# A change to a kernel

A Trainium2 kernel in raw Bass for eight cores. Each change is traced through the code before it is run; then its result is given, and at the end why.

## The inputs

From the reference program:

~~~python
D_MODEL = 1024
BATCH = 16
SEQ = 2048
DEPTH = 2
MEM_TOKENS = 256
HEAD_DIM = 64
MIX_WIDTH = D_MODEL
MLA_WIDTH = MIX_WIDTH // 2
MEM_WIDTH = MIX_WIDTH // 4
CONV_CH = MIX_WIDTH - MLA_WIDTH - MEM_WIDTH
N_MLA_HEADS = MLA_WIDTH // HEAD_DIM
N_MEM_HEADS = MEM_WIDTH // HEAD_DIM
QK_NOPE_DIM = 64
QK_ROPE_DIM = 32
QK_HEAD_DIM = QK_NOPE_DIM + QK_ROPE_DIM
V_HEAD_DIM = HEAD_DIM
Q_LORA_RANK = D_MODEL // 4
KV_LORA_RANK = D_MODEL // 8
CONV_K = 3
IN_SPLITS = (Q_LORA_RANK, KV_LORA_RANK, QK_ROPE_DIM, MEM_WIDTH, CONV_CH, CONV_CH, CONV_CH)
IN_PROJ_WIDTH = sum(IN_SPLITS)
D_FF = 2816
N_EXPERTS = 8
TOP_K = 2
EXPERT_FF = D_FF // TOP_K
N_DENSE = (DEPTH + 1) // 2
N_MOE = DEPTH // 2
Q_BLOCK = 128
ROPE_THETA = 10000.0
EPS = 1e-6
kernel_name = 'hybrid_mla_mem_shortconv_moe'
def setup_inputs(seed: int = 0) -> dict:
    key = jax.random.key(seed)
    ks = jax.random.split(key, 24)
    f32 = jnp.float32
    def nrm(k, shape, fan_in):
        return jax.random.normal(k, shape, f32) * (fan_in ** -0.5)
    def gain(k, shape):
        return 1.0 + 0.02 * jax.random.normal(k, shape, f32)
    L = DEPTH
    return {
        'x': jax.random.normal(ks[0], (BATCH, SEQ, D_MODEL), f32),
        'mem': jax.random.normal(ks[1], (BATCH, MEM_TOKENS, D_MODEL), f32),
        'g_mix': gain(ks[2], (L, D_MODEL)),
        'w_in': nrm(ks[3], (L, D_MODEL, IN_PROJ_WIDTH), D_MODEL),
        'g_q_lat': gain(ks[4], (L, Q_LORA_RANK)),
        'w_q_up': nrm(ks[5], (L, Q_LORA_RANK, N_MLA_HEADS * QK_HEAD_DIM), Q_LORA_RANK),
        'g_kv_lat': gain(ks[6], (L, KV_LORA_RANK)),
        'w_kv_up': nrm(ks[7], (L, KV_LORA_RANK, N_MLA_HEADS * (QK_NOPE_DIM + V_HEAD_DIM)), KV_LORA_RANK),
        'g_q_mla': gain(ks[8], (L, QK_HEAD_DIM)),
        'g_k_mla': gain(ks[9], (L, QK_HEAD_DIM)),
        'g_mem': gain(ks[10], (L, D_MODEL)),
        'w_mem_kv': nrm(ks[11], (L, D_MODEL, 2 * MEM_WIDTH), D_MODEL),
        'g_q_mem': gain(ks[12], (L, HEAD_DIM)),
        'g_k_mem': gain(ks[13], (L, HEAD_DIM)),
        'conv_w': nrm(ks[14], (L, CONV_K, CONV_CH), CONV_K),
        'g_out': gain(ks[15], (L, MIX_WIDTH)),
        'w_out': nrm(ks[16], (L, MIX_WIDTH, D_MODEL), MIX_WIDTH),
        'g_ffn': gain(ks[17], (L, D_MODEL)),
        'w_dense_gu': nrm(ks[18], (N_DENSE, D_MODEL, 2 * D_FF), D_MODEL),
        'w_dense_down': nrm(ks[19], (N_DENSE, D_FF, D_MODEL), D_FF),
        'w_router': nrm(ks[20], (N_MOE, D_MODEL, N_EXPERTS), D_MODEL),
        'w_expert_gu': nrm(ks[21], (N_MOE, N_EXPERTS, D_MODEL, 2 * EXPERT_FF), D_MODEL),
        'w_expert_down': nrm(ks[22], (N_MOE, N_EXPERTS, EXPERT_FF, D_MODEL), EXPERT_FF),
    }
~~~

## The kernel

This version passes the check below. Parts that the changes do not touch are left out, as marked.

~~~python
import math
import numpy as np
import concourse.bass as bass
import concourse.mybir as mybir
from concourse.bass_utils import run_bass_kernel_spmd
F32 = mybir.dt.float32
BF16 = mybir.dt.bfloat16
I32 = mybir.dt.int32
U32 = mybir.dt.uint32
U8 = mybir.dt.uint8
ALU = mybir.AluOpType
AF = mybir.ActivationFunctionType
AX = mybir.AxisListType
NCORES = 8
SEQ_PER_CORE = 2
S = 2048
D = 1024
KC = 8
TB = 512
# ... lines 20 to 22 left out
NH = 8
# ... lines 24 to 36 left out
NTOK = SEQ_PER_CORE * S
NE = 8
EB = 256
NBLK = 2 * NTOK // EB + NE - 1
# ... lines 41 to 47 stand in the diff
class Op:
    __slots__ = ("q", "sem", "fn", "deps", "qidx", "semidx", "waits", "signal", "sigval", "clock", "inc")
class Prog:
    QUEUES = ("pe", "act", "dve", "pool", "sp")
# ... lines 52 to 60 left out
    def add(self, q, fn, reads=(), writes=(), dma=False):
        op = Op()
        op.q = q
        op.fn = fn
        op.signal = False
        op.waits = []
        deps = set()
        pk = [k for k in reads if isinstance(k, str) and k.startswith("ps")]
# ... lines 69 to 86 left out
        if dma:
            rr = self.dma_rr.get(q, 0)
            op.sem = "dma_%s_%d" % (q, rr % self.NDMA)
# ... lines 90 to 100 left out
        op.deps = deps
# ... lines 102 to 108 left out
        for _ in range(2):
# ... lines 110 to 115 left out
    def finalize(self):
        clocks = {q: {} for q in self.QUEUES}
        for op in self.ops:
            clk = clocks[op.q]
            need = {}
            for d in op.deps:
# ... lines 122 to 129 left out
                if cur is None or cur.semidx < d.semidx:
# ... lines 131 to 148 left out
    def replay(self, q, e, sems):
        for op in self.qops[q]:
            for d in op.waits:
                e.wait_ge(sems[d.sem], d.sigval)
            if op.fn is None:
                if op.signal:
                    e.nop(nofuse=True).then_inc(sems[op.sem], op.inc)
# ... lines 156 to 162 left out
    def alloc(self):
        assert self.free, "psum exhausted"
        return self.free.pop(0)
    def release(self, b):
        self.free.append(b)
class Arena:
# ... lines 169 to 174 left out
        self.off = {}
    def alloc(self, name, shape, dt, at=None):
        nbytes = int(np.prod(shape[1:])) * (2 if dt == BF16 else 4)
        nbytes = (nbytes + 63) // 64 * 64
        if at is None:
            off = self.cur
            self.cur += nbytes
        else:
            off = at
        assert off + nbytes <= self.END, ("sbuf overflow", name, off, nbytes)
        self.n += 1
        self.off[name] = off
        return self.nc.alloc_sbuf_tensor_at("%s_%d" % (name, self.n), list(shape), dt, offset=off)
def build_program(cfg=None):
    cfg = cfg or {}
    nc = bass.Bass("TRN2", target_bir_lowering=False)
    for fn, why in ((getattr(nc, "allow_low_precision", None), "bf16 matmul operands, fp32 accumulation"),
                    (getattr(nc, "allow_non_contiguous_dma", None), "weight re-layout")):
# ... lines 193 to 197 left out
    P = Prog()
    PS = PsumPool(range(3, 8))
    def din(name, shape):
        return nc.dram_tensor(name, list(shape), F32, kind="ExternalInput").ap()
# ... lines 202 to 210 left out
    wr_d = din("w_router", [1, D, 8])
    wegu_d = din("w_expert_gu_t", [NE * EFF, 2048])
    wed_d = din("w_expert_down", [NE * EFF, D])
# ... lines 214 to 226 stand in the diff
    psA = nc.alloc_psum_tensor("psA", [128, 1024], F32)
    psB = nc.alloc_psum_tensor("psB", [128, 512], F32)
    ps = [None, None, None] + [nc.alloc_psum_tensor("psb%d" % i, [128, 512], F32) for i in range(3, 8)]
    def PK(b):
        return "ps%d" % b
    A = Arena(nc)
# ... lines 233 to 237 left out
    cmask = A.alloc("cmask", [128, 128], BF16)
    identb = A.alloc("identb", [128, 128], BF16)
    onesb = A.alloc("onesb", [128, 128], BF16)
    umat = A.alloc("umat", [128, 128], BF16)
    iota8 = A.alloc("iota8", [128, 8], F32)
    base8 = A.alloc("base8", [128, 8], F32)
# ... lines 244 to 254 stand in the diff
    vmaug = [A.alloc("vmaug%d" % i, [128, 2, NMH, 65], BF16) for i in range(2)]
    PERS_END = A.cur
    w_in = A.alloc("w_in", [128, KC, WIN_COLS], BF16)
# ... lines 258 to 263 left out
    qT = [A.alloc("qT%d" % i, [96, NH, TB], BF16) for i in range(2)]
# ... lines 265 to 270 left out
    kvT = A.alloc("kvT", [128, TB], BF16)
    sql = A.alloc("sql", [128, 3, TB], BF16)
    sqr = [A.alloc("sqr%d" % i, [128, TB], BF16) for i in range(3)]
    qmt = [A.alloc("qmt%d" % i, [128, 256], BF16) for i in range(4)]
    qtk = [A.alloc("qtk%d" % i, [128, NH, 96], BF16) for i in range(2)]
    ktk = [A.alloc("ktk%d" % i, [128, NH, 96], BF16) for i in range(2)]
    qpe = [A.alloc("qpe%d" % i, [128, NH, 32], F32) for i in range(2)]
# ... lines 278 to 284 stand in the diff
    vb = A.alloc("vb", [128, 2, TB + 4], F32)
    cy = A.alloc("cy", [128, 2, TB], F32)
    ocn = [A.alloc("ocn%d" % i, [128, 2, TB], BF16) for i in range(2)]
    PTA = [A.alloc("PTA%d" % i, [128, 2 * TB], BF16) for i in range(2)]
    PTB = [A.alloc("PTB%d" % i, [128, TB], BF16) for i in range(2)]
    oev = [A.alloc("oev%d" % i, [128, TB], F32) for i in range(1)]
# ... lines 291 to 295 left out
    gBf = A.alloc("gBf", [128, D], F32)
    rtab = [A.alloc("rtab%d" % i, [128, 16, 32], BF16) for i in range(4)]
    MIX_END = A.cur
    K0 = A.off["kfT"]
    def mem_bufs(tag, base):
        tok = A.alloc("memtok" + tag, [128, D], F32, at=base)
        w = A.alloc("wmem" + tag, [128, KC, 512], BF16, at=base + 4096)
        mt = A.alloc("memT" + tag, [128, KC, MEMT], BF16, at=base + 12288)
        rs = A.alloc("mrs" + tag, [128, MEMT], F32, at=base)
        sk = A.alloc("msk" + tag, [128, MEMT], BF16, at=base + 1024)
        ss = A.alloc("mss" + tag, [128, 8], F32, at=base + 16384)
# ... lines 307 to 312 stand in the diff
    sintb = A.alloc("sintb", [128, 16, 16], F32, at=K0 + 32768 + 1024)
    gpe2 = A.alloc("gpe2", [128, 2, 64], F32, at=K0 + 32768 + 2048)
    colidx = A.alloc("colidx", [128, 128], F32, at=K0 + 32768 + 2560)
    rtab1 = [A.alloc("rtab1%d" % i, [128, 16, 32], BF16, at=K0 + 36864 + i * 1024) for i in range(4)]
    pos16 = A.alloc("pos16", [128, 16], F32, at=K0 + 24576 + 4 * 1024)
    inv16 = A.alloc("inv16", [128, 16], F32, at=K0 + 24576 + 4 * 1024 + 64)
    A.cur = PERS_END
# ... lines 320 to 331 left out
    A.cur = PERS_END
    GU = [A.alloc("GU%d" % i, [128, NJ, 2048], BF16) for i in range(2)]
    DN = [A.alloc("DN%d" % i, [128, NJ, D], BF16) for i in range(2)]
    hb = [A.alloc("hb%d" % i, [128, 2, HROW], BF16) for i in range(3)]
    hTe = [A.alloc("hTe%d" % i, [128, KC, EB], BF16) for i in range(2)]
    Ae = [A.alloc("Ae%d" % i, [128, NJ, EB], BF16) for i in range(2)]
    sse = [A.alloc("sse%d" % i, [128, EB], F32) for i in range(2)]
    ysb = [A.alloc("ysb%d" % i, [128, D], F32) for i in range(3)]
    wsel = [A.alloc("wsel%d" % i, [128, 2], F32) for i in range(2)]
    wtmp = [A.alloc("wtmp%d" % i, [128, 2, 8], F32) for i in range(2)]
    thr = A.alloc("thr", [128, 8, 16], F32)
    cge = A.alloc("cge", [128, 8, 16], F32)
    csm = A.alloc("csm", [128, 8, 8], F32)
# ... lines 345 to 350 stand in the diff
    MOE_END = A.cur
    if cfg.get("verbose"):
        print("SBUF: pers_end", PERS_END, "mix_end", MIX_END, "ffn_end", FFN_END, "moe_end", MOE_END, "limit", Arena.END)
    def MM(out, lhsT, rhs, start, stop, r, w):
        P.add("pe", lambda e: e.matmul(out, lhsT, rhs, start=start, stop=stop), r, w)
    def TR(out, in_, r, w, idn=None):
        idn = ident[:] if idn is None else idn
# ... lines 358 to 364 left out
    def ACT(out, in_, func, r, w, scale=1.0, bias=0.0, accum=None):
        cost("act", in_)
        if accum is None:
            P.add("act", lambda e: e.activation(out, in_, func, bias=bias, scale=scale), r, w)
        else:
            P.add("act", lambda e: e.activation(out, in_, func, bias=bias, scale=scale, accum_out=accum), r, w)
    def TS(out, in0, s1, s2, op0, op1, r, w, q="dve"):
        cost(q, in0)
        if op1 is None:
            P.add(q, lambda e: e.tensor_scalar(out, in0, s1, None, op0), r, w)
        else:
            P.add(q, lambda e: e.tensor_scalar(out, in0, s1, s2, op0, op1), r, w)
    def STT(out, in0, scalar, in1, op0, op1, r, w, q="dve"):
        cost(q, in0)
        P.add(q, lambda e: e.scalar_tensor_tensor(out, in0, scalar, in1, op0, op1), r, w)
    def TT(out, in0, in1, op, r, w, q="dve"):
        cost(q, in0)
        P.add(q, lambda e: e.tensor_tensor(out, in0, in1, op), r, w)
    def MEMSET(ap, val, w, q="dve"):
        P.add(q, lambda e: e.memset(ap, val), (), w)
    def CP(out, in_, r, w):
        cost("dve", in_)
        P.add("dve", lambda e: e.tensor_copy(out, in_), r, w)
    def RSUM(out, in_, r, w):
        cost("dve", in_)
        P.add("dve", lambda e: e.reduce_sum(out, in_, AX.X), r, w)
    def SCAT(out, idx, in_, r, w, add=False):
        off = bass.IndirectOffsetOnAxis(ap=idx, axis=0)
        if add:
            return P.add("pool", lambda e: e.indirect_dma_start(out=out, out_offset=off, in_=in_, in_offset=None,
                                                                compute_op=ALU.add), r, w, dma=True)
        return P.add("pool", lambda e: e.indirect_dma_start(out=out, out_offset=off, in_=in_, in_offset=None),
                     r, w, dma=True)
    nreg = [0]
    def RDMA(out, src, size, ncopy, col, r, w):
        def fn(e):
            nreg[0] += 1
            with e.register("ro%d" % nreg[0]) as rg:
                e.reg_load(rg, col)
                v = e.snap(rg, donate=True).with_bounds(min_val=0, max_val=src.shape[0] - size)
                ap = src[bass.DynSlice(v, size)].rearrange("(s p f) -> p s f", s=ncopy, p=128)
                return e.dma_start(out=out, in_=ap)
        return P.add("sp", fn, r, w, dma=True)
    def DMA(q, out, in_, r, w):
        return P.add(q, lambda e: e.dma_start(out=out, in_=in_), r, w, dma=True)
    def RSTD(out, in_ps, r, w):
        ACT(out, in_ps, AF.Ln, r, w, bias=epsc[0:out.shape[0], 0:1])
        ACT(out, out, AF.Exp, w, w, scale=-0.5)
# ... lines 413 to 421 left out
    tabops = []
    def emit_init():
        P.add("pool", lambda e: e.iota(pidx[:, 0:1], [[0, 1]], base=0, channel_multiplier=1,
                                       allow_small_or_imprecise_dtypes=True), (), ["pidx"])
        P.add("pool", lambda e: e.iota(colidx[:], [[1, 128]], base=0, channel_multiplier=0,
                                       allow_small_or_imprecise_dtypes=True), (), ["colidx"])
        P.add("pool", lambda e: e.iota(pos16[:], [[128, 16]], base=0, channel_multiplier=1,
                                       allow_small_or_imprecise_dtypes=True), (), ["pos16"])
        P.add("pool", lambda e: e.iota(iota8[:], [[1, 8]], base=0, channel_multiplier=0,
                                       allow_small_or_imprecise_dtypes=True), (), ["iota8"])
        P.add("pool", lambda e: e.iota(base8[:], [[REG * EB, 8]], base=0, channel_multiplier=0,
                                       allow_small_or_imprecise_dtypes=True), (), ["base8"])
# ... lines 434 to 440 stand in the diff
        MEMSET(onesb[:], 1.0, ["onesb"])
        MEMSET(macc[:], 0.0, ["macc"])
        MEMSET(epsc[:], EPS, ["epsc"])
        MEMSET(ones256[:], 1.0 / 256, ["ones256"])
        MEMSET(ones128[:], 1.0 / 128, ["ones128"])
        MEMSET(blk64[:], 0.0, ["blk64"])
        MEMSET(blk64[0:64, 0:64], 1.0 / 64, ["blk64"])
# ... lines 448 to 466 left out
        for l in (0, 1):
            tb, nm = (rtab, "rtab") if l == 0 else (rtab1, "rtab1")
            for qi, off in enumerate((0, 32)):
                CG, SG = tb[2 * qi], tb[2 * qi + 1]
                g0 = gpe2[:, l, off:off + 16].unsqueeze(1).to_broadcast([128, 16, 16])
                g1 = gpe2[:, l, off + 16:off + 32].unsqueeze(1).to_broadcast([128, 16, 16])
                TT(CG[:, :, 0:16], costb[:], g0, ALU.mult, ["tab", "gpe"], [(nm, 2 * qi)])
                TT(CG[:, :, 16:32], costb[:], g1, ALU.mult, ["tab", "gpe"], [(nm, 2 * qi)])
                STT(SG[:, :, 0:16], sintb[:], -1.0, g1, ALU.mult, ALU.mult, ["tab", "gpe"], [(nm, 2 * qi + 1)])
                TT(SG[:, :, 16:32], sintb[:], g0, ALU.mult, ["tab", "gpe"], [(nm, 2 * qi + 1)])
# ... lines 477 to 485 stand in the diff
            MEMSET(gx[64:96, l, 0:1], sc_mla, ["gx"])
            STT(gx[0:64, l, 0:1], gcol(l, G_Q96, 0, 64), sc_mla, gcol(l, G_K96, 0, 64), ALU.mult, ALU.mult, ["gains"],
                ["gx"])
            STT(gx[:, l, 1:2], gcol(l, G_QMEM), sc_mem, gcol(l, G_KMEM), ALU.mult, ALU.mult, ["gains"], ["gx"])
    last_act = [None]
    def emit_precast(i):
# ... lines 492 to 505 stand in the diff
    def emit_mixer_weights(l, prefetch=False):
        ex = HG_KEYS if prefetch else []
        DMA("pool", w_in[:], win_d[l].rearrange("(k p) n -> p k n", p=128), (), ["w_in"] + ex)
        DMA("pool", w_q[:], wq_d[l].rearrange("(k p) n -> p k n", p=128), (), ["w_q"] + ex)
        DMA("pool", w_kv[:], wkv_d[l], (), ["w_kv"] + ex)
        DMA("pool", w_out[:], wout_d[l].rearrange("(k p) n -> p k n", p=128), (), ["wo"] + ex)
# ... lines 512 to 577 left out
        ACT(out, out, AF.Exp, w, w, scale=-0.5)
    NT = SEQ_PER_CORE * NTB
    cnt = {"st": 0, "sqr": 0, "hr": 0, "oev": 0, "qtk": 0}
    def ring(nm, bufs):
        i = cnt[nm] % len(bufs)
        cnt[nm] += 1
        return bufs[i], (nm, i)
# ... lines 585 to 598 left out
    def xsrc(l, g, j):
        s, t = g // NTB, g % NTB
        r = t * TB + j * 128
        if l == 0:
            return x_d[s, r:r + 128, :], []
        row = s * S + r
# ... lines 605 to 613 stand in the diff
        s, t = g // NTB, g % NTB
        c0 = t * TB
        p = g % 2
        slot = g % NSL
# ... lines 618 to 620 left out
        def itA(j):
            x, xk = xuse()
            if j == 0:
                MEMSET(acz[p][:, 0:4], 0.0, [("acz", p, i) for i in range(4)])
            h, hk, R, rk = rms_rows(x, xk, gBm, "gBm", acz[p][:, j:j + 1], ("acz", p, j))
            hbuf[j] = (h, hk)
            yield
            LNEXP(R[:, 0:1], acz[p][:, j:j + 1], [("acz", p, j)], [rk])
            yield
            STT(h[:, 0:D], x[:], R[:, 0:1], gBm[:], ALU.mult, ALU.mult, [xk, rk, "gBm"], [hk])
        def itB(j):
            h, hk = hbuf[j]
            b = PS.alloc()
            for k in range(KC):
                TR(BF(b)[:, k * 128:(k + 1) * 128], h[:, k * 128:(k + 1) * 128], [hk, "identb"], [PK(b)], identb[:])
            EV(hT[:, :, j * 128:(j + 1) * 128], BF(b).rearrange("p (k t) -> p k t", k=KC), [PK(b)], [("hT", j)])
            PS.release(b)
            yield
# ... lines 639 to 804 left out
        def itN():
            b = PS.alloc()
            for cc in range(2):
                MM(ps[b][:], ones256[:], sql[:, cc, :], cc == 0, cc == 1, [("sql", cc), "ones256"], [PK(b)])
            RSTD(cu[:], ps[b][:], [PK(b)], ["cu"])
            PS.release(b)
            yield
# ... lines 812 to 818 stand in the diff
        return first, second, [itM()]
    def nop():
        return
        yield
    def out_items(l, g):
# ... lines 824 to 826 left out
        xb = {}
        lgb = {}
        def itON(j):
            if j == 0:
                MEMSET(acz[p][:, 4:16], 0.0, [("acz", p, i) for i in range(4, 16)])
            q_, qk = ring("sqr", sqr)
            R, rk = ring("st", st)
            ok = ("otk", po, j)
            a0, a1 = ("acz", p, 4 + 2 * j), ("acz", p, 5 + 2 * j)
            ACT(q_[:], otk[po][:, j, 0:512], AF.Square, [ok], [qk, a0], scale=1.0 / math.sqrt(512.0),
                accum=acz[p][:, 4 + 2 * j:5 + 2 * j])
            q2, q2k = ring("sqr", sqr)
            ACT(q2[:, 0:256], otk[po][:, j, 512:768], AF.Square, [ok], [q2k, a1], scale=1.0 / 16,
                accum=acz[p][:, 5 + 2 * j:6 + 2 * j])
            yield
            LNEXP(R[:, 0:2], acz[p][:, 4 + 2 * j:6 + 2 * j], [a0, a1], [rk])
            yield
            TS(otk[po][:, j, 0:512], otk[po][:, j, 0:512], R[:, 0:1], None, ALU.mult, None, [ok, rk], [ok])
            TS(otk[po][:, j, 512:768], otk[po][:, j, 512:768], R[:, 1:2], None, ALU.mult, None, [ok, rk], [ok])
        def itOT(i):
            b = PS.alloc()
            for ci in range(2):
                c = 2 * i + ci
                for j in range(4):
                    TR(BF(b)[:, ci * 512 + j * 128:ci * 512 + (j + 1) * 128], otk[po][:, j, c * 128:(c + 1) * 128],
                       [("otk", po, j), "identb"], [PK(b)], identb[:])
            for ci in range(2):
                c = 2 * i + ci
                EV(oT[:, c, :], BF(b)[:, ci * 512:(ci + 1) * 512], [PK(b), "gains"], [("oT", c)], scale=gcol(l, G_OUT + c))
            PS.release(b)
            yield
        def itO(j):
            x, xk = xuse()
            row = s * S + t * TB + j * 128
            tk = slice(j * 128, (j + 1) * 128)
            for half in range(2):
                hs = slice(half * 512, (half + 1) * 512)
                b = PS.alloc()
                for c in range(8):
                    if c < 6:
                        lh, lk = oT[:, c, tk], ("oT", c)
                    else:
                        lh, lk = ocn[p][:, c - 6, tk], ("ocn", p)
                    MM(ps[b][:], lh, w_out[:, c, hs], c == 0, c == 7, [lk, "wo"], [PK(b)])
                TT(x[:, hs], x[:, hs], ps[b][:], ALU.add, [xk, PK(b)], [xk])
                PS.release(b)
            if l == 0:
# ... lines 874 to 881 stand in the diff
            STT(h[:, 0:D], x[:], R[:, 0:1], gBf[:], ALU.mult, ALU.mult, [xk, rk, "gBf"], [hk])
        def itH(j):
            x, xk, h, hk, R, rk = xb[j]
            b = PS.alloc()
            for k in range(KC):
                TR(BF(b)[:, k * 128:(k + 1) * 128], h[:, k * 128:(k + 1) * 128], [hk, "identb"], [PK(b)], identb[:])
            EV(h2T[:], BF(b).rearrange("p (k t) -> p k t", k=KC), [PK(b)], ["h2T"])
            PS.release(b)
            blk = t * 4 + j
            DMA("sp", h2_d[s, blk], h2T[:], ["h2T"], [("h2", s, blk)])
            yield
        def itX(j):
            x, xk, h, hk, R, rk = xb[j]
            for half in range(2):
                b = PS.alloc()
                for ci in range(4):
                    c = half * 4 + ci
                    TR(ps[b][:, ci * 128:(ci + 1) * 128], x[:, c * 128:(c + 1) * 128], [xk, "ident"], [PK(b)])
                EV(xT[:], ps[b][:].rearrange("p (c t) -> p c t", c=4), [PK(b)], ["xT"])
                PS.release(b)
                if half == 0:
                    yield
                    bL = lgb[j] = PS.alloc()
# ... lines 905 to 958 stand in the diff
            self.pre = pre
            self.items = list(items)
            self.n = len(self.items)
            self.done = 0
            self.act = []
        def advance(self):
            self.act = [it for it in self.act if next(it, "END") != "END"]
        def finish(self):
            while self.act:
                self.advance()
        def step(self):
            self.advance()
            nx = self.items.pop(0)
            if next(nx, "END") != "END":
                self.act.append(nx)
            self.done += 1
        def upto(self, n):
            while self.done < min(n, self.n):
                self.step()
        def drain(self):
            self.upto(self.n)
            self.finish()
# ... lines 981 to 993 left out
    def groups_of(g):
# ... lines 995 to 997 left out
        while i < len(ch):
            cap = 1024 if len(groups) % 2 == 0 else 512
            pos = 0
            grp = []
# ... lines 1002 to 1011 left out
    def attention(l, g, side):
# ... lines 1013 to 1021 left out
        def front(i):
            grp, tot = groups[i]
            if i % 2 == 0:
                S_, sk, PT, pk = psA, ["ps0", "ps1"], PTA[(i // 2) % 2], ("PTA", (i // 2) % 2)
            else:
                S_, sk, PT, pk = psB, ["ps2"], PTB[(i // 2) % 2], ("PTB", (i // 2) % 2)
            used = set()
            for c in grp:
                h, pos, n = c["h"], c["pos"], c["n"]
                bk = sk[pos // 512]
# ... lines 1032 to 1049 stand in the diff
                PT, pk = PTA[(i // 2) % 2], ("PTA", (i // 2) % 2)
            else:
                PT, pk = PTB[(i // 2) % 2], ("PTB", (i // 2) % 2)
            for c in grp:
                hk = (c["kind"], c["h"])
                h, pos, n, q0 = c["h"], c["pos"], c["n"], c["q0"]
                if c["first"]:
# ... lines 1057 to 1107 left out
    def emit_mixer_layer(l):
# ... lines 1109 to 1121 left out
        for _ in range(NXR - 1):
# ... lines 1123 to 1138 left out
        for g in range(NT):
            items = out_items(l, g - 1) if g > 0 else []
            post = []
            if g + 1 < NT:
                f, sec, post = proj_items(l, g + 1)
                if (g + 1) % NTB == 0 and NSL == NTB:
                    items = items + f
                    post = sec + post
                else:
                    items = items + f + sec
            lo = (l * NT + g) * NPC // (2 * NT)
            hi = (l * NT + g + 1) * NPC // (2 * NT)
# ... lines 1151 to 1163 stand in the diff
        P.fence()
    def emit_tables():
        P.add("pool", lambda e: e.iota(thr[:], [[0, 8], [EB, 16]], base=0, channel_multiplier=0,
                                       allow_small_or_imprecise_dtypes=True), (), ["thr"])
        P.add("pool", lambda e: e.iota(bi[:], [[1, NBLK]], base=0, channel_multiplier=0,
                                       allow_small_or_imprecise_dtypes=True), (), ["bi"])
# ... lines 1170 to 1184 left out
        TT(bge[:], bi[:].unsqueeze(2).to_broadcast([128, NBLK, 8]),
           csm[:, 4, :].unsqueeze(1).to_broadcast([128, NBLK, 8]), ALU.is_ge, K + ["bi"], ["bge"])
        B = ["bsm"]
        RSUM(bsm[:, 0, :], bge[:], ["bge"], B)
        TT(ehot[:], iota8[:].unsqueeze(1).to_broadcast([128, NBLK, 8]),
           bsm[:, 0, :].unsqueeze(2).to_broadcast([128, NBLK, 8]), ALU.is_equal, B + ["iota8"], ["ehot"])
        TT(bge[:], ehot[:], csm[:, 6, :].unsqueeze(1).to_broadcast([128, NBLK, 8]), ALU.mult, K + ["ehot"], ["bge"])
# ... lines 1192 to 1202 stand in the diff
            TS(tabf[:, :, 1 + len(GRPS) + i], bsm[:, 5, :], float(EFF * 2048), float(a * 128 * 2048), ALU.mult, ALU.add,
# ... lines 1204 to 1217 stand in the diff
            for i, (a, b_) in enumerate(DGRPS):
# ... lines 1219 to 1224 stand in the diff
                bT = PS.alloc()
                pv = ps[bT][:].bitcast(BF16)
                for ki in range(4):
                    k = q * 4 + ki
# ... lines 1229 to 1250 stand in the diff
                for half in range(2):
                    for k in range(KC):
                        MM(ps[bg][:, half * EB:(half + 1) * EB], GU[p2][:, j, k * 256 + half * 128:k * 256 + half * 128 + 128],
                           hTe[p2][:, k, :], k == 0, k == KC - 1, [("GU", p2, gi), ("hTe", p2, k // 4)], [PK(bg)])
                si = j % 2
                ACT(sse[si][:], ps[bg][:, 0:EB], AF.Silu, [PK(bg)], [("sse", si)])
                TT(Ae[p2][:, j, :], sse[si][:], ps[bg][:, EB:2 * EB], ALU.mult, [("sse", si), PK(bg)], [("Ae", p2, j)])
# ... lines 1258 to 1260 left out
            for s_ in range(2):
                y3 = yi % 3
                yi += 1
                for half in range(2):
                    bO = PS.alloc()
                    for j in range(NJ):
                        gi = next(i for i, (a, b_) in enumerate(DGRPS) if a <= j < b_)
                        MM(ps[bO][:], Ae[p2][:, j, s_ * 128:(s_ + 1) * 128], DN[p2][:, j, half * 512:(half + 1) * 512],
                           j == 0, j == NJ - 1, [("Ae", p2, j), ("DN", p2, gi)], [PK(bO)])
                    dst = ysb[y3][:, half * 512:(half + 1) * 512]
                    if half == 0:
                        ACT(dst, ps[bO][:], AF.Copy, [PK(bO), ("wsel", p2)], [("ysb", y3)], scale=wsel[p2][:, s_:s_ + 1])
                    else:
# ... lines 1274 to 1280 stand in the diff
        return outs
    def load_ht(s, t, ex=()):
        DMA("act", HT[:, 4 * t:4 * t + 4].rearrange("p b k t -> p b (k t)"),
# ... lines 1284 to 1300 left out
    def emit_ffn(s, prefetch_l=None, side=None):
# ... lines 1302 to 1304 left out
        for ui in range(2):
            gc0, uc0, dr0 = ui * EFF, 2816 + ui * EFF, ui * EFF
            for j in range(NJ):
# ... lines 1308 to 1312 left out
                if ui == 0 and 2 <= j < 10:
                    for b in range(2 * (j - 2), 2 * (j - 2) + 2):
                        row = s * S + b * 128
# ... lines 1316 to 1342 left out
            for half in range(2):
                hs = slice(half * 512, (half + 1) * 512)
                for b in range(16):
# ... lines 1346 to 1351 left out
                    if ui == 1 and half == 1:
                        row = s * S + b * 128
# ... lines 1354 to 1358 left out
    P.fence(exclude=early | set(tabops))
# ... lines 1360 to 1367 left out
    for _ in ml1:
# ... lines 1369 to 1383 left out
    with contextlib.ExitStack() as st:
        sems = {nm: st.enter_context(nc.semaphore("s_" + nm)) for nm in sem_names}
# ... lines 1386 to 1399 left out
        def _(e):
            P.replay("sp", e, sems)
    return nc, P
def prep_weights(inp):
# ... lines 1404 to 1409 left out
    R = np.zeros((2, 128, 2 * D + 64), np.float32)
# ... lines 1411 to 1416 left out
        gk = np.asarray(inp["g_k_mla"][l], np.float32)
# ... lines 1418 to 1464 left out
~~~

## The check

Each version is built for the chip and then run in the instruction-level simulator with its race detector on. The run must end, and the outputs must be finite and agree with the reference within bounds. A version can fail by a data race, a semaphore race, a deadlock, NaN or inf, wrong values, a read of memory that it has not written, or a refusal by the build. The simulator fills memory that was never written with NaN and refuses most reads of bytes that still belong to an earlier tile.

## Change 1, to the kernel above

~~~diff
--- before.py
+++ after.py
@@ -41,7 +41,7 @@
 REG = NTOK // EB + 1
 HROW = 1056
 DUMPB = NE * REG
-HSROWS = (DUMPB + 1) * EB
+HSROWS = DUMPB * EB
 GRPS = ((0, 3), (3, 6), (6, 9), (9, 11))
 DGRPS = ((0, 6), (6, 11))
 NCOLT = 1 + len(GRPS) + len(DGRPS)
@@ -214,13 +214,13 @@
     grep_d = din("g_rep", [2, 128, 2 * D + 64])
     gains_d = din("gains", [2, 128, NG])
     y_d = nc.dram_tensor("y", [NTOK + 128, D], F32, kind="ExternalOutput").ap()
-    hs_d = nc.dram_tensor("hs_rows", [HSROWS, HROW], BF16).ap()
+    hs_d = nc.dram_tensor("hs_rows", [NTOK + 128, HROW], BF16).ap()
+    id_d = nc.dram_tensor("slot_ids", [HSROWS, 1], I32).ap()
+    id_flat = id_d.rearrange("r f -> (r f)")
     gub_d = nc.dram_tensor("gu_bf", [NE * EFF, 2048], BF16).ap()
     dnb_d = nc.dram_tensor("dn_bf", [NE * EFF, D], BF16).ap()
-    hs_u8 = hs_d.bitcast(U8).rearrange("r f -> (r f)")
     gub_u8 = gub_d.bitcast(U8).rearrange("r f -> (r f)")
     dnb_u8 = dnb_d.bitcast(U8).rearrange("r f -> (r f)")
-    pad_d = nc.dram_tensor("pad_rows", [128, HROW], BF16).ap()
     rt_d = nc.dram_tensor("rope_rows", [4, 128, 16, 32], BF16).ap()
     xs_d = nc.dram_tensor("xs_rows", [NTOK, D], F32).ap()
     h2_d = nc.dram_tensor("h2_rows", [SEQ_PER_CORE, 16, 128, KC, 128], BF16).ap()
@@ -244,11 +244,12 @@
     macc = A.alloc("macc", [128, 8], BF16)
     wr_sb = A.alloc("wr_sb", [128, KC, 8], F32)
     wrg = A.alloc("wrg", [128, KC, 8], F32)
-    rsm = [A.alloc("rsm%d" % i, [128, 96], F32) for i in range(2)]
-    rix = [A.alloc("rix%d" % i, [128, 8], U32) for i in range(2)]
-    rpos = [A.alloc("rpos%d" % i, [128, 2], I32) for i in range(4)]
-    rmask = [A.alloc("rmask%d" % i, [128, 8], BF16) for i in range(2)]
+    rsm = [A.alloc("rsm%d" % i, [128, 148], F32) for i in range(2)]
+    rix = [A.alloc("rix%d" % i, [128, 16], U32) for i in range(2)]
+    rpos = [A.alloc("rpos%d" % i, [128, 4], I32) for i in range(2)]
+    rmask = [A.alloc("rmask%d" % i, [128, 16], BF16) for i in range(2)]
     pidx = A.alloc("pidx", [128, 8], F32)
+    rid = A.alloc("rid", [128, NTOK // 128], I32)
     gains = A.alloc("gains", [128, 2, NG], F32)
     gx = A.alloc("gx", [128, 2, 2], F32)
     kmT = [A.alloc("kmT%d" % i, [128, 2, MEMT], BF16) for i in range(2)]
@@ -278,7 +279,7 @@
     rb = A.alloc("rb", [128, NH, 32], F32)
     kpe = A.alloc("kpe", [128, 4, 32], F32)
     kb_ = A.alloc("kb", [128, 32], F32)
-    st = [A.alloc("st%d" % i, [128, 64], F32) for i in range(6)]
+    st = [A.alloc("st%d" % i, [128, 32], F32) for i in range(8)]
     acz = [A.alloc("acz%d" % i, [128, 16], F32) for i in range(2)]
     lst = [A.alloc("lst%d" % i, [128, 4, 8], F32) for i in range(2)]
     cu = A.alloc("cu", [128, TB], F32)
@@ -307,6 +308,7 @@
         return (tok, w, mt, rs, sk, ss)
     MB0 = mem_bufs("a", K0)
     zrow0 = A.alloc("zrow0", [128, HROW], BF16, at=K0 + 40960)
+    dmp0 = A.alloc("dmp0", [128, 3, 128], I32, at=K0 + 40960 + 2112)
     itmp = [A.alloc("itmp%d" % i, [128, 16, 16], F32, at=K0 + 24576 + i * 1024) for i in range(3)]
     iint = A.alloc("iint", [128, 16, 16], I32, at=K0 + 24576 + 3 * 1024)
     costb = A.alloc("costb", [128, 16, 16], F32, at=K0 + 32768)
@@ -345,6 +347,7 @@
     bi = A.alloc("bi", [128, NBLK], F32)
     bge = A.alloc("bge", [128, NBLK, 8], F32)
     ehot = A.alloc("ehot", [128, NBLK, 8], F32)
+    idx = [A.alloc("idx%d" % i, [128, 2], I32) for i in range(4)]
     bsm = A.alloc("bsm", [128, 6, NBLK], F32)
     tabf = A.alloc("tabf", [128, NBLK, NCOLT], F32)
     tabi = A.alloc("tabi", [128, NBLK, NCOLT], I32)
@@ -434,7 +437,7 @@
         DMA("sp", gains[:], gains_d.rearrange("l p g -> p l g"), (), ["gains"])
         DMA("sp", wr_sb[:], wr_d[0].rearrange("(k p) e -> p k e", p=128), (), ["wr_sb"])
         TS(ident[:], colidx[:], pidx[:, 0:1], None, ALU.is_equal, None, ["colidx", "pidx"], ["ident"])
-        TS(cmask[:], colidx[:], pidx[:, 0:1], None, ALU.is_ge, None, ["colidx", "pidx"], ["cmask"])
+        TS(cmask[:], colidx[:], pidx[:, 0:1], -30000.0, ALU.is_lt, ALU.mult, ["colidx", "pidx"], ["cmask"])
         CP(identb[:], ident[:], ["ident"], ["identb"])
         ACT(inv16[:], colidx[:, 0:16], AF.Exp, ["colidx"], ["inv16"], scale=-math.log(10000.0) / 16.0)
         TS(umat[:], colidx[:], pidx[:, 0:1], None, ALU.is_gt, None, ["colidx", "pidx"], ["umat"])
@@ -477,9 +480,12 @@
         for i in range(4):
             tabops.append(DMA("sp", rt_d[i], rtab1[i][:], [("rtab1", i)], ["rt_d"]))
         MEMSET(zrow0[:], 0.0, ["zrow0"], q="pool")
-        P.add("pool", lambda e: e.iota(zrow0[:, D:D + 2].bitcast(I32), [[0, 1]], base=NTOK, channel_multiplier=1),
-              (), ["zrow0"])
-        tabops.append(DMA("sp", pad_d.bitcast(U32), zrow0[:].bitcast(U32), ["zrow0"], ["pad_d"]))
+        tabops.append(DMA("sp", hs_d[NTOK:NTOK + 128, :], zrow0[:], ["zrow0"], [("hrow", NTOK // 128)]))
+        P.add("pool", lambda e: e.iota(dmp0[:], [[0, 3], [1, 128]], base=NTOK, channel_multiplier=0), (), ["dmp0"])
+        n = HSROWS // 128
+        tabops.append(DMA("sp", id_flat.rearrange("(p n) -> p n", p=128),
+                          dmp0[:].rearrange("p a b -> p (a b)")[:, 0:n], ["dmp0"], ["idfill"]))
+        P.add("pool", lambda e: e.iota(rid[:], [[128, NTOK // 128]], base=0, channel_multiplier=1), (), ["rid"])
         sc_mla = 1.0 / math.sqrt(96.0)
         sc_mem = 1.0 / math.sqrt(64.0)
         for l in range(2):
@@ -492,14 +498,6 @@
         r0, r1 = i * 128, (i + 1) * 128
         for q_, dst, src, key in (("pool", gub_d, wegu_d, "gub"), ("pool", dnb_d, wed_d, "dnb")):
             op = DMA(q_, dst[r0:r1, :], src[r0:r1, :], (), [(key, i)])
-            if last_act[0] is not None:
-                op.deps.add(last_act[0])
-    def emit_prefill(i):
-        n = HSROWS // 128
-        a, b = i * n // 44, (i + 1) * n // 44
-        if b > a:
-            op = DMA("pool", hs_d[a * 128:b * 128, :].rearrange("(r p) f -> p r f", p=128),
-                     pad_d.unsqueeze(1).to_broadcast([128, b - a, HROW]), ["pad_d"], [("hspf", i)])
             if last_act[0] is not None:
                 op.deps.add(last_act[0])
     HG_KEYS = [("HT", t_) for t_ in range(NTB)] + [("gu", i_) for i_ in range(4)]
@@ -605,9 +603,10 @@
         return xs_d[row:row + 128, :], [("xs", row // 128)]
     def BF(b):
         return ps[b][:].bitcast(BF16)
-    def rms_rows(x, xk, gB, gk, acol, ak):
+    def rms_rows(x, xk, gB, gk, acol, ak, R=None, rk=None):
         h, hk = ring("hr", hr)
-        R, rk = ring("st", st)
+        if R is None:
+            R, rk = ring("st", st)
         ACT(h[:, 0:D], x[:], AF.Square, [xk], [hk, ak], scale=1.0 / 32, accum=acol)
         return h, hk, R, rk
     def proj_items(l, g):
@@ -812,7 +811,7 @@
             for cc in range(2):
                 STT(ocn[p][:, cc, :], cy[:, cc, :], gcol(l, G_OUT + 6 + cc), cu[:], ALU.mult, ALU.mult,
                     [("cy", cc), "cu", "gains"], [("ocn", p)])
-        first = [itA(0), itA(1), itB(0), itA(2), itB(1), itA(3), itB(2), itB(3),
+        first = [itA(0), itA(1), nop(), itB(0), itA(2), itB(1), itA(3), nop(), itB(2), itB(3),
                  itC(0), itC(1), itC(2), itZ(0), itZ(1), itS(), itZ(2), itZ(3), itU(0)]
         second = [itD(0), itV(0), itK(0), itW(0), itD(1), itEq(0), itK(1), itEk(0), itU(1), itD(2), itV(1), itK(2), itEq(1),
                   itEk(1), itD(3), itW(1), itK(3), itEq(2), itEk(2), itN(), itEq(3), itEk(3)]
@@ -874,8 +873,11 @@
                 DMA("sp", xs_d[row:row + 128, :], x[:], [xk], [("xs", row // 128)])
             else:
                 DMA("sp", y_d[row:row + 128, :], x[:], [xk], [("y0", row // 128)])
-            h, hk, R, rk = rms_rows(x, xk, gBf, "gBf", acz[p][:, 12 + j:13 + j], ("acz", p, 12 + j))
-            xb[j] = (x, xk, h, hk, R, rk)
+            R, rk = ring("st", st)
+            xb[j] = [x, xk, None, None, R, rk]
+            yield
+            h, hk, _, _ = rms_rows(x, xk, gBf, "gBf", acz[p][:, 12 + j:13 + j], ("acz", p, 12 + j), R, rk)
+            xb[j][2:4] = [h, hk]
             yield
             LNEXP(R[:, 0:1], acz[p][:, 12 + j:13 + j], [("acz", p, 12 + j)], [rk])
             yield
@@ -905,54 +907,74 @@
                 for ci in range(4):
                     k = half * 4 + ci
                     MM(ps[bL][:, 0:8], xT[:, ci, :], wrg[:, k, :], k == 0, k == KC - 1, ["xT", "wrg"], [PK(bL)])
-            R2 = rsm[j % 2]
-            TS(R2[:, 8:16], ps[bL][:, 0:8], R[:, 0:1], None, ALU.mult, None, [PK(bL), rk], [("rsm", j % 2)])
+            R2 = rsm[j // 2]
+            TS(R2[:, (j % 2) * 8:(j % 2) * 8 + 8], ps[bL][:, 0:8], R[:, 0:1], None, ALU.mult, None, [PK(bL), rk],
+               [("rsm", j // 2, j % 2)])
             PS.release(bL)
-        def itR(j):
-            x, xk, h, hk, Rn, rnk = xb[j]
-            gt = g * 4 + j
-            row = gt * 128
-            pz = j % 2
+        def itR(j0):
+            pz = j0 // 2
             R = rsm[pz]
             rk, ik, mk = ("rsm", pz), ("rix", pz), ("rmask", pz)
-            pk = ("rpos", j)
-            P.add("dve", lambda e, R=R: e.max(R[:, 16:24], R[:, 8:16]), [rk], [rk])
-            P.add("dve", lambda e, R=R, pz=pz: e.max_index(rix[pz][:], R[:, 16:24], R[:, 8:16]), [rk], [ik])
-            CP(R[:, 3:5], rix[pz][:, 0:2], [ik], [rk])
-            oh = R[:, 24:40].rearrange("p (a b) -> p a b", a=2)
-            TT(oh, iota8[:].unsqueeze(1).to_broadcast([128, 2, 8]), R[:, 3:5].unsqueeze(2).to_broadcast([128, 2, 8]),
+            lk = [("rsm", pz, 0), ("rsm", pz, 1)]
+            pk = ("rpos", pz)
+            for a in range(2):
+                lg, mx = R[:, a * 8:a * 8 + 8], R[:, 16 + a * 8:24 + a * 8]
+                P.add("dve", lambda e, o=mx, i=lg: e.max(o, i), lk, [rk])
+            for a in range(2):
+                lg, mx = R[:, a * 8:a * 8 + 8], R[:, 16 + a * 8:24 + a * 8]
+                P.add("dve", lambda e, o=rix[pz][:, a * 8:a * 8 + 8], m_=mx, i=lg: e.max_index(o, m_, i), [rk] + lk, [ik])
+            CP(R[:, 32:36].rearrange("p (a b) -> p a b", a=2), rix[pz][:].rearrange("p (a b) -> p a b", a=2)[:, :, 0:2],
+               [ik], [rk])
+            oh = R[:, 36:68].rearrange("p (a b) -> p a b", a=4)
+            oh4 = R[:, 36:68].rearrange("p (j a b) -> p j a b", j=2, a=2)
+            TT(oh, iota8[:].unsqueeze(1).to_broadcast([128, 4, 8]), R[:, 32:36].unsqueeze(2).to_broadcast([128, 4, 8]),
                ALU.is_equal, ["iota8", rk], [rk])
-            TT(rmask[pz][:], R[:, 24:32], R[:, 32:40], ALU.add, [rk], [mk])
-            TT(R[:, 64:65], R[:, 17:18], R[:, 16:17], ALU.subtract, [rk], [rk])
-            ACT(R[:, 65:66], R[:, 64:65], AF.Exp, [rk], [(rk, "e")])
-            P.add("pool", lambda e, h=h, row=row: e.iota(h[:, D:D + 2].bitcast(I32), [[0, 1]], base=row,
-                                                         channel_multiplier=1), [], [(hk, "t")])
-            MEMSET(h[:, D + 18:HROW], 0.0, [(hk, "z")], q="pool")
+            rm = rmask[pz][:].rearrange("p (j b) -> p j b", j=2)
+            TT(rm, oh4[:, :, 0, :], oh4[:, :, 1, :], ALU.add, [rk], [mk])
+            mxv = R[:, 16:32].rearrange("p (j b) -> p j b", j=2)
+            TT(R[:, 68:70].unsqueeze(2), mxv[:, :, 1:2], mxv[:, :, 0:1], ALU.subtract, [rk], [rk])
+            ACT(R[:, 70:72], R[:, 68:70], AF.Exp, [rk], [(rk, "e")])
+            for a in range(2):
+                h, hk = xb[j0 + a][2:4]
+                MEMSET(h[:, D + 16:HROW], 0.0, [(hk, "z")], q="pool")
             yield
             bR = PS.alloc()
-            MM(ps[bR][:, 0:8], umat[:], rmask[pz][:], True, False, ["umat", mk], [PK(bR)])
-            MM(ps[bR][:, 0:8], onesb[:], macc[:], False, True, ["onesb", "macc"], [PK(bR)])
-            TT(macc[:], macc[:], rmask[pz][:], ALU.add, ["macc", mk], ["macc"])
-            TS(R[:, 66:67], R[:, 65:66], 1.0, None, ALU.add, None, [rk, (rk, "e")], [rk])
-            P.add("dve", lambda e, R=R: e.reciprocal(R[:, 67:68], R[:, 66:67]), [rk], [rk])
-            TT(R[:, 68:69], R[:, 65:66], R[:, 67:68], ALU.mult, [rk, (rk, "e")], [rk])
-            TS(R[:, 72:80], R[:, 24:32], R[:, 67:68], None, ALU.mult, None, [rk], [rk])
-            STT(h[:, D + 2:D + 18].bitcast(F32), R[:, 32:40], R[:, 68:69], R[:, 72:80], ALU.mult, ALU.add,
-                [rk], [(hk, "w")])
-            TT(R[:, 40:48], ps[bR][:, 0:8], base8[:], ALU.add, [PK(bR), "base8"], [rk])
+            MM(ps[bR][:, 0:16], umat[:], rmask[pz][:], True, False, ["umat", mk], [PK(bR)])
+            MM(ps[bR][:, 0:16].rearrange("p (j b) -> p j b", j=2), onesb[:], macc[:].unsqueeze(1).to_broadcast([128, 2, 8]),
+               False, False, ["onesb", "macc"], [PK(bR)])
+            MM(ps[bR][:, 8:16], onesb[:], rmask[pz][:, 0:8], False, True, ["onesb", mk], [PK(bR)])
+            TT(macc[:], macc[:], rmask[pz][:, 0:8], ALU.add, ["macc", mk], ["macc"])
+            TT(macc[:], macc[:], rmask[pz][:, 8:16], ALU.add, ["macc", mk], ["macc"])
+            TS(R[:, 72:74], R[:, 70:72], 1.0, None, ALU.add, None, [rk, (rk, "e")], [rk])
+            P.add("dve", lambda e, R=R: e.reciprocal(R[:, 74:76], R[:, 72:74]), [rk], [rk])
+            TT(R[:, 76:78], R[:, 70:72], R[:, 74:76], ALU.mult, [rk, (rk, "e")], [rk])
+            tmp = R[:, 80:96].rearrange("p (j b) -> p j b", j=2)
+            TT(tmp, oh4[:, :, 1, :], R[:, 76:78].unsqueeze(2).to_broadcast([128, 2, 8]), ALU.mult, [rk], [rk])
+            for a in range(2):
+                h, hk = xb[j0 + a][2:4]
+                STT(h[:, D:D + 16].bitcast(F32), oh4[:, a, 0, :], R[:, 74 + a:75 + a], tmp[:, a, :], ALU.mult, ALU.add,
+                    [rk], [(hk, "w")])
+            pos = R[:, 96:112].rearrange("p (j b) -> p j b", j=2)
+            TT(pos, ps[bR][:, 0:16].rearrange("p (j b) -> p j b", j=2), base8[:].unsqueeze(1).to_broadcast([128, 2, 8]),
+               ALU.add, [PK(bR), "base8"], [rk])
             PS.release(bR)
-            TT(R[:, 48:64].rearrange("p (a b) -> p a b", a=2), oh,
-               R[:, 40:48].unsqueeze(1).to_broadcast([128, 2, 8]), ALU.mult, [rk], [rk])
-            RSUM(R[:, 5:7], R[:, 48:64].rearrange("p (a b) -> p a b", a=2), [rk], [rk])
-            CP(rpos[j][:], R[:, 5:7], [rk], [pk])
-            for c in range(2):
-                SCAT(hs_d.bitcast(U32), rpos[j][:, c:c + 1], h[:].bitcast(U32),
-                     [hk, (hk, "t"), (hk, "z"), (hk, "w"), pk], [("hsw", gt, c)])
-        items = [itON(0), itON(1), itON(2), itON(3), nop(), itOT(0), itOT(1), itOT(2)]
+            for a in range(2):
+                TT(R[:, 112 + 16 * a:128 + 16 * a].rearrange("p (a b) -> p a b", a=2), oh4[:, a],
+                   pos[:, a, :].unsqueeze(1).to_broadcast([128, 2, 8]), ALU.mult, [rk], [rk])
+            RSUM(R[:, 144:148], R[:, 112:144].rearrange("p (a b) -> p a b", a=4), [rk], [rk])
+            CP(rpos[pz][:], R[:, 144:148], [rk], [pk])
+            for a in range(2):
+                h, hk = xb[j0 + a][2:4]
+                gt = g * 4 + j0 + a
+                DMA("sp", hs_d[gt * 128:(gt + 1) * 128, :], h[:], [hk, (hk, "z"), (hk, "w")], [("hrow", gt)])
+                for c in range(2):
+                    SCAT(id_d, rpos[pz][:, 2 * a + c:2 * a + c + 1], rid[:, gt:gt + 1], [pk, "rid", "idfill"],
+                         [("ids", gt, c)])
+        items = [itON(0), itON(1), itON(2), itON(3), nop(), nop(), itOT(0), itOT(1), itOT(2)]
         if l == 0:
-            items += [itO(0), itO(1), itH(0), itO(2), itH(1), itO(3), itH(2), itH(3)]
+            items += [itO(0), itO(1), nop(), itH(0), itO(2), itH(1), itO(3), nop(), itH(2), itH(3)]
         else:
-            items += [itO(0), itX(0), itO(1), itR(0), itX(1), itO(2), itR(1), itX(2), itO(3), itR(2), itX(3), itR(3)]
+            items += [itO(0), itO(1), itX(0), itX(1), itR(0), itO(2), itO(3), itX(2), itX(3), itR(2)]
         return items
     class Sched:
         def __init__(self, items, pre=0):
@@ -1032,18 +1054,16 @@
                 used.add(bk)
                 if c["kind"] == "mla":
                     MM(S_[:, pos:pos + n], kfT[0:96, c["slot"], h, c["kb"] * 128:(c["kb"] + 1) * 128],
-                       qT[p][0:96, h, c["q0"]:TB], True, True,
+                       qT[p][0:96, h, c["q0"]:TB], True, not c["diag"],
                        [("kfT", c["slot"], c["kb"])] + [("qT", p, j) for j in range(c["q0"] // 128, 4)], [bk])
+                    if c["diag"]:
+                        MM(S_[:, pos:pos + 128], identb[:], cmask[:], False, True, ["identb", "cmask"], [bk])
                 else:
                     cc, r0 = h // 2, (h % 2) * 64
                     MM(S_[:, pos:pos + n], kmT[s][r0:r0 + 64, cc, c["kb"] * 128:(c["kb"] + 1) * 128],
                        qmT[r0:r0 + 64, cc, :], True, True, [("kmT", s), "qmT"], [bk])
             ACT(PT[:, 0:tot], S_[:, 0:tot], AF.Exp, sorted(used), [pk])
             last_act[0] = P.ops[-1]
-            for c in grp:
-                if c["diag"]:
-                    TT(PT[:, c["pos"]:c["pos"] + 128], PT[:, c["pos"]:c["pos"] + 128], cmask[:], ALU.mult, [pk, "cmask"],
-                       [pk])
         def back(i):
             grp, tot = groups[i]
             if i % 2 == 0:
@@ -1151,13 +1171,11 @@
             for n_, i in enumerate(range(lo, hi)):
                 def pc(i=i):
                     emit_precast(i)
-                    if l == 0:
-                        emit_prefill(i)
                     yield
                 items.insert(len(items) * (n_ + 1) // (hi - lo + 1) + n_ if items else 0, pc())
             if l == 0 and g == NT - 1:
                 ffn_preload()
-            attention(l, g, Sched(items, 10 if g > 0 else 0))
+            attention(l, g, Sched(items, 11 if g > 0 else 0))
             if post:
                 Sched(post).drain()
         Sched(out_items(l, NT - 1)).drain()
@@ -1192,11 +1210,8 @@
         RSUM(bsm[:, 1, :], bge[:], ["bge"], B)
         TT(bsm[:, 2, :], bsm[:, 1, :], bi[:], ALU.add, B + ["bi"], B)
         TS(bsm[:, 3, :], bsm[:, 0, :], 7.5, None, ALU.is_gt, None, B, B)
-        TS(bsm[:, 4, :], bi[:], -1.0, float(DUMPB), ALU.mult, ALU.add, ["bi"], B)
-        TT(bsm[:, 4, :], bsm[:, 4, :], bsm[:, 3, :], ALU.mult, B, B)
-        TT(bsm[:, 2, :], bsm[:, 2, :], bsm[:, 4, :], ALU.add, B, B)
         TT(bsm[:, 5, :], bsm[:, 0, :], bsm[:, 3, :], ALU.subtract, B, B)
-        TS(tabf[:, :, 0], bsm[:, 2, :], float(EB * HROW * 2), None, ALU.mult, None, B, ["tabf"])
+        TS(tabf[:, :, 0], bsm[:, 2, :], float(EB), None, ALU.mult, None, B, ["tabf"])
         for i, (a, b_) in enumerate(GRPS):
             TS(tabf[:, :, 1 + i], bsm[:, 5, :], float(EFF * 4096), float(a * 128 * 4096), ALU.mult, ALU.add, B, ["tabf"])
         for i, (a, b_) in enumerate(DGRPS):
@@ -1204,14 +1219,14 @@
                B, ["tabf"])
         CP(tabi[:], tabf[:], ["tabf"], ["tabi"])
     def emit_experts():
-        HSW = [("hsw", g, c) for g in range(NTOK // 128) for c in range(2)]
+        IDS = [("ids", g, c) for g in range(NTOK // 128) for c in range(2)] + ["idfill"]
+        HRW = [("hrow", g) for g in range(NTOK // 128 + 1)]
         GUB = [("gub", i_) for i_ in range(NPC)]
         DNB = [("dnb", i_) for i_ in range(NPC)]
         outs = []
         Y0 = [("y0", g) for g in range(NTOK // 128)]
         def load(b):
-            w2, h3 = b % 2, b % 3
-            RDMA(hb[h3][:].bitcast(U8), hs_u8, EB * HROW * 2, 2, tabi[0:1, b, 0:1], ["tabi"] + HSW, [("hb", h3)])
+            w2 = b % 2
             for i, (a, b_) in enumerate(GRPS):
                 RDMA(GU[w2][:, a:b_, :].bitcast(U8), gub_u8, (b_ - a) * 128 * 4096, b_ - a, tabi[0:1, b, 1 + i:2 + i],
                      ["tabi"] + GUB, [("GU", w2, i)])
@@ -1219,6 +1234,20 @@
                 c = 1 + len(GRPS) + i
                 RDMA(DN[w2][:, a:b_, :].bitcast(U8), dnb_u8, (b_ - a) * 128 * 2048, b_ - a, tabi[0:1, b, c:c + 1],
                      ["tabi"] + DNB, [("DN", w2, i)])
+        def loadh(b):
+            h3, i4 = b % 3, b % 4
+            def fn(e):
+                nreg[0] += 1
+                with e.register("ro%d" % nreg[0]) as rg:
+                    e.reg_load(rg, tabi[0:1, b, 0:1])
+                    v = e.snap(rg, donate=True).with_bounds(min_val=0, max_val=HSROWS - EB)
+                    return e.dma_start(out=idx[i4][:], in_=id_flat[bass.DynSlice(v, EB)].rearrange("(s p) -> p s", p=128))
+            P.add("sp", fn, ["tabi"] + IDS, [("idx", i4)], dma=True)
+            for s_ in range(2):
+                off = bass.IndirectOffsetOnAxis(ap=idx[i4][:, s_:s_ + 1], axis=0)
+                P.add("pool", lambda e, s_=s_, off=off: e.indirect_dma_start(out=hb[h3][:, s_, :], out_offset=None, in_=hs_d,
+                                                                             in_offset=off),
+                      [("idx", i4)] + HRW, [("hb", h3, s_)], dma=True)
         def transp(b):
             h3, p2 = b % 3, b % 2
             for q in range(2):
@@ -1229,22 +1258,27 @@
                     for s_ in range(2):
                         o = ki * EB + s_ * 128
                         P.add("pe", lambda e, o=pv[:, o:o + 128], i=hb[h3][:, s_, k * 128:(k + 1) * 128]:
-                              e.transpose(o, i, identb[:]), [("hb", h3), "identb"], [PK(bT)])
+                              e.transpose(o, i, identb[:]), [("hb", h3, s_), "identb"], [PK(bT)])
                 dst = hTe[p2][:, q * 4:(q + 1) * 4, :].rearrange("p k t -> p (k t)")
                 if q == 0:
                     CP(dst, pv, [PK(bT)], [("hTe", p2, q)])
                 else:
                     ACT(dst, pv, AF.Copy, [PK(bT)], [("hTe", p2, q)])
                 PS.release(bT)
-            TT(wtmp[p2][:], hb[h3][:, :, D + 2:D + 18].bitcast(F32),
-               ehot[:, b, :].unsqueeze(1).to_broadcast([128, 2, 8]), ALU.mult, [("hb", h3), "ehot"], [("wtmp", p2)])
+            TT(wtmp[p2][:], hb[h3][:, :, D:D + 16].bitcast(F32),
+               ehot[:, b, :].unsqueeze(1).to_broadcast([128, 2, 8]), ALU.mult, [("hb", h3, 0), ("hb", h3, 1), "ehot"],
+               [("wtmp", p2)])
             RSUM(wsel[p2][:], wtmp[p2][:], [("wtmp", p2)], [("wsel", p2)])
+        loadh(0)
         load(0)
+        loadh(1)
         load(1)
         transp(0)
         yi = 0
         for b in range(NBLK):
-            p2, h3 = b % 2, b % 3
+            p2, i4 = b % 2, b % 4
+            if b + 2 < NBLK:
+                loadh(b + 2)
             for j in range(NJ):
                 gi = next(i for i, (a, b_) in enumerate(GRPS) if a <= j < b_)
                 bg = PS.alloc()
@@ -1274,7 +1308,7 @@
                         TS(dst, ps[bO][:], wsel[p2][:, s_:s_ + 1], None, ALU.mult, None, [PK(bO), ("wsel", p2)],
                            [("ysb", y3)])
                     PS.release(bO)
-                outs.append(SCAT(y_d, hb[h3][:, s_, D:D + 2].bitcast(I32), ysb[y3][:], [("hb", h3), ("ysb", y3)] + Y0, ["y"],
+                outs.append(SCAT(y_d, idx[i4][:, s_:s_ + 1], ysb[y3][:], [("idx", i4), ("ysb", y3)] + Y0, ["y"],
                                  add=True))
             if b + 2 < NBLK:
                 load(b + 2)
~~~

### Trace

**Step 1. Hunks in order.**
- `HSROWS` becomes `DUMPB * EB`.
- `hs_d` shrinks to NTOK+128 rows. `id_d`/`id_flat` appear; `hs_u8` and `pad_d` go.
- `rsm` is 148 wide, `rix` and `rmask` 16, `rpos` two of 4 columns; `rid` is new.
- `st` becomes eight buffers of 32 columns.
- `dmp0` is placed behind `zrow0`; `idx` gets four buffers.
- `cmask` becomes additive, -30000.
- Init writes the pad rows, the id fill and `rid`; `emit_prefill` goes.
- `rms_rows` takes an optional R; `itO` gains a yield; nops are added and layer 1's items reordered.
- `itR` handles two token tiles.
- The diagonal mask moves to a PE matmul.
- `pre` goes from 10 to 11.
- Tables drop the dump redirect.
- Experts load ids, then gather rows; `y` is scattered by `idx`.

**Step 2. Sizes and fill.** NTOK=4096, REG=17, DUMPB=136, HSROWS=34816, n=272. `dmp0` has 384 columns and `[:, 0:272]` fits. 128·272=34816, so every id is filled, with 4096..4223. `hs_d` and `y_d` both have 4224 rows, so all ids are in bounds. `zrow0` is 1056·2=2112 bytes, so `dmp0` starts exactly at its end and takes 1536 bytes. `rtab1` ends at K0+40960. Both new DMAs are in `tabops`, as the pad DMA was. The lines that order `tabops` against later users of that region are left out.

**Step 3. Duplicate dump ids?** 272 is not a multiple of 128, so a chunk crossing a row of the fill holds 4096..4111 twice. The DMA page says one of the duplicate accumulates lands. Those rows lie past NTOK, and every addend is zero because `zrow0` carries zero weights. Real tokens occur once per expert, so no real row is doubled within one DMA.

**Step 4. Attention mask.** `(col < p) * -30000` puts the penalty where the key exceeds the query, the complement of the old `is_ge`. identb.T @ cmask gives cmask. The first matmul has start True and writes n columns; the mask matmul follows at once on PE with start False, so its 128 columns have their bits set and add. The next chunk's start clears bits of the bank, but the earlier chunk is already complete. The first chunk's other columns get no matmul with stop of their own; the PSUM page says `last_mm` has no effect on hardware. Exp of about -30000 is 0. Both operands start at partition 0, and the Exp waits on `used`.

**Step 5. Layer 1 order, with itO(0) at step n.** `step` advances active items before starting a new one.
- n+1: O0 squares and sets `xb[0][2:4]`; O1 starts.
- n+2: O0 LNEXP, O1 squares; X0 starts and unpacks a complete list.
- n+3: O0 writes h; O1 LNEXP; X0 finishes, reading the ready R; X1 starts.
- n+4: O1 writes h; X1 finishes; R(0) starts.
- n+5: R(0) finishes; O2 starts. n+6: O3. n+7: X2. n+8: X3. n+9: R(2).

Could `xT` be overwritten between halves? X0 completes inside the advance that precedes X1's start, so no. At most two h buffers are live: O2 takes its own at n+6, after R(0) has emitted its DMA. x0 is read after itO(1)'s `xuse` but before itO(2)'s. The old itA pair already had such a distance: STT of x0 came in the step after itA(1) began. The body of `xuse` is left out.

**Step 6. Layer 0 order.** O0 n, O1 n+1, nop n+2, H0 n+3: O0's STT is emitted in the advance at n+3, just before H0 starts. O2 n+4, H1 n+5; O1's STT falls at n+4. O3 n+6, nop n+7, H2 n+8, H3 n+9: O3's STT falls in the advance at n+9. For itA, the STT of A0 comes at the nop, before B0. `pc` items only add advances. `pre`: 4+2+3+2=11, the same point as 4+1+3+2=10.

**Step 7. Routing for two tiles.** Logits sit in 0:16, maxima 16:32, indices 32:36, one-hots 36:68, difference 68:70, exp 70:72, then 72:74, 74:76, 76:78, tmp 80:96, pos 96:112, products 112:144, sums 144:148. Nothing overlaps and width 148 suffices. Keys: the TS writes `("rsm", j//2, j%2)`, which `lk` reads; the Exp output has its own key, read by both users.

Does tile 1 count tile 0? The bank gets umat·mask for 16 columns, macc broadcast to both halves, then onesb·rmask[0:8] into 8:16. That is the right exclusive count. All accumulate on bits set by the first matmul. `macc` reaches at most 32 per cell, exact in bf16. Positions stay below 7·4352+4096=34560, in range.

**Step 8. h row.** Weights fill D:D+16 (8 fp32, byte 2048, aligned), the memset D+16:1056. The DMA reads all three keys, so ring reuse waits on it. `rid[p, gt]` = 128·gt+p is the row written. Every SCAT reads `idfill`, so the fill cannot land after a real id. `rpos[pz]` is rewritten only after its scatters, through `pk`.

**Step 9. Blocks past the end.** With bsm0=8, ehot is zero, bsm1=0, bsm2=bi. Block 34 therefore reads region 2's first block: real ids. Does that damage y? `wsel` sums ehot products, giving 0; the expert output is finite, so +0 is added. Writes of y share key `y` and are serialised. bsm5 is 7, so weight loads stay in bounds. The id start is at most 135·256=34560, exactly HSROWS-EB.

**Step 10. Expert rings.** At b=0 `loadh(2)` fills idx2 and hb2. At b=5, `loadh(7)` writes idx3, last read by block 3's scatter, and hb1, last read by transp(4); both are keyed. At b=36, `loadh(38)` is the last. Gathers wait on `idx` and all 33 `hrow` keys; id loads wait on all 64 `ids` plus `idfill`. SP's id load does not wait on the gather that follows it, so no cycle forms. The DMA accesses DRAM and SBUF only; the 4-byte strided id read is slow but legal. Reordering `loadh` ahead of `load` adds no wait on a later op.

**Step 11. Space.** Persistent: rsm +512, rid +128, rpos -128, so +512; st -512, so the mixer net is 0. MoE grows 768 bytes: its listed buffers make 189440 above PERS_END, whose value is left out. Hidden users of `st` above column 31 cannot be checked.

**Step 12. Weighing.** No printed line yields a fault. The riskiest new access is the gather and scatter through `idx` for partially filled and past-end blocks; its bounds and order are closed by the full `idfill` and the SCATs' read of `idfill`. What remains is in unseen lines: the `tabops` wait over `dmp0`, `st` columns, and the x ring. The forecast is a pass.

Verdict before the run: it passes the check (chance of passing: 80 in 100).

### Result

The version was refused by the build.

~~~text
ValueError: Your last dimension for slot_ids ap.ap=[[1, 128], [128, 2]] isn't contiguous! This results in O(n) DMAs for 1 element each. Fix or silence with `dma_start(..., allow_slow_non_contiguous=True)` or `with nc.allow_non_contiguous_dma(reason=...)`, which add [1, 1] padding
  line 1433, in build_program: @block.sync
  line 1435, in _: P.replay("sp", e, sems)
  line 157, in replay: ins = op.fn(e)
  line 1244, in fn: return e.dma_start(out=idx[i4][:], in_=id_flat[bass.DynSlice(v, EB)].rearrange("(s p) -> p s", p=128))
~~~

## Why change 1 failed

Another version passed the same check. Against the failing version (the hunks that bear on the fault; one other is left out):

~~~diff
--- before.py
+++ after.py
@@ -308,7 +308,7 @@
         return (tok, w, mt, rs, sk, ss)
     MB0 = mem_bufs("a", K0)
     zrow0 = A.alloc("zrow0", [128, HROW], BF16, at=K0 + 40960)
-    dmp0 = A.alloc("dmp0", [128, 3, 128], I32, at=K0 + 40960 + 2112)
+    dmp0 = A.alloc("dmp0", [128, 2, 128, 2], I32, at=K0 + 40960 + 2112)
     itmp = [A.alloc("itmp%d" % i, [128, 16, 16], F32, at=K0 + 24576 + i * 1024) for i in range(3)]
     iint = A.alloc("iint", [128, 16, 16], I32, at=K0 + 24576 + 3 * 1024)
     costb = A.alloc("costb", [128, 16, 16], F32, at=K0 + 32768)
@@ -481,10 +481,10 @@
             tabops.append(DMA("sp", rt_d[i], rtab1[i][:], [("rtab1", i)], ["rt_d"]))
         MEMSET(zrow0[:], 0.0, ["zrow0"], q="pool")
         tabops.append(DMA("sp", hs_d[NTOK:NTOK + 128, :], zrow0[:], ["zrow0"], [("hrow", NTOK // 128)]))
-        P.add("pool", lambda e: e.iota(dmp0[:], [[0, 3], [1, 128]], base=NTOK, channel_multiplier=0), (), ["dmp0"])
-        n = HSROWS // 128
-        tabops.append(DMA("sp", id_flat.rearrange("(p n) -> p n", p=128),
-                          dmp0[:].rearrange("p a b -> p (a b)")[:, 0:n], ["dmp0"], ["idfill"]))
+        P.add("pool", lambda e: e.iota(dmp0[:], [[0, 2], [1, 128], [0, 2]], base=NTOK, channel_multiplier=0), (), ["dmp0"])
+        n = HSROWS // 512
+        tabops.append(DMA("sp", id_flat.rearrange("(p n) -> p n", p=n), dmp0[0:n].rearrange("p a b c -> p (a b c)"),
+                          ["dmp0"], ["idfill"]))
         P.add("pool", lambda e: e.iota(rid[:], [[128, NTOK // 128]], base=0, channel_multiplier=1), (), ["rid"])
         sc_mla = 1.0 / math.sqrt(96.0)
         sc_mem = 1.0 / math.sqrt(64.0)
@@ -1241,11 +1241,11 @@
                 with e.register("ro%d" % nreg[0]) as rg:
                     e.reg_load(rg, tabi[0:1, b, 0:1])
                     v = e.snap(rg, donate=True).with_bounds(min_val=0, max_val=HSROWS - EB)
-                    return e.dma_start(out=idx[i4][:], in_=id_flat[bass.DynSlice(v, EB)].rearrange("(s p) -> p s", p=128))
+                    return e.dma_start(out=idx[i4][:], in_=id_flat[bass.DynSlice(v, EB)].rearrange("(p s) -> p s", p=128))
             P.add("sp", fn, ["tabi"] + IDS, [("idx", i4)], dma=True)
             for s_ in range(2):
                 off = bass.IndirectOffsetOnAxis(ap=idx[i4][:, s_:s_ + 1], axis=0)
-                P.add("pool", lambda e, s_=s_, off=off: e.indirect_dma_start(out=hb[h3][:, s_, :], out_offset=None, in_=hs_d,
+                P.add("pool", lambda e, s_=s_, off=off: e.indirect_dma_start(out=hb[h3][:, s_, :].bitcast(U32), out_offset=None, in_=hs_d.bitcast(U32),
                                                                              in_offset=off),
                       [("idx", i4)] + HRW, [("hb", h3, s_)], dma=True)
         def transp(b):
~~~

The refused line is in `loadh`: `in_=id_flat[bass.DynSlice(v, EB)].rearrange("(s p) -> p s", p=128)`. With `EB` 256, `(s p)` gives p step 1, count 128, and s step 128, count 2. The source pattern is therefore `[[1, 128], [128, 2]]`, exactly the one in the message. Its last dimension steps 128 elements, so every 4-byte id is an element of its own. The builder raises this when `replay` calls `fn` for the SP queue, before any simulation.

The deciding rule comes from the message: in raw Bass, as here, a DMA whose last dimension is strided is refused unless the builder is told to allow it. The DMA page gives the cost, one descriptor per element, and advises a rearrangement that makes the last dimension contiguous; it states no refusal.

The repair uses `"(p s) -> p s"`, whose steps are 2 and 1, so the last dimension is contiguous. That removes the cause and sets no allowance. Column s now holds slots 2p+s. The old fill, consecutive ids, would then repeat dump ids within one column, because a column takes every second slot of the 256 and so meets only 64 of the 128 ids. The new fill repeats each id in adjacent pairs, `[[0, 2], [1, 128], [0, 2]]`, over 68 rows of 512 (68·512 = 34816). An untouched block thus gives each column 128 distinct ids.

On a chip. The build refuses this version, so no program exists and nothing reaches a chip.

The trace in hindsight. Step 10 had the right access and the wrong verdict: "the 4-byte strided id read is slow but legal". The legality was assumed; the pattern was never written out, and neither the code nor a page was cited for it. Writing out `"(s p) -> p s"` with p=128 gives a last step of 128. Step 12's "No printed line yields a fault" is false for the same reason: the refused line is printed in the diff.

The printed code warned of the rule: `build_program` looks up `getattr(nc, "allow_non_contiguous_dma", None)` with the reason "weight re-layout", so the builder has a check on such patterns. The message shows that no allowance was in force for this call. The removed `RDMA` load of `hb` had no such trouble, since its `"(s p f) -> p s f"` ends in the contiguous f.

The arithmetic of the other steps holds on recount: 34816 slots, the duplicates 4096..4111 in step 3, and 189440 bytes in step 11. Step 3's duplicates are gone from untouched blocks in the passing version.

To carry over. When a change replaces a load of whole rows by a load of single elements from a flat DRAM tensor, write out the step and count of each dimension after the rearrange, and check that the last step is 1 or that an allowance covers that call.
